# A change to a kernel

A Trainium2 kernel in raw Bass. Each change is traced through the code before it is run; then its result is given, and at the end why.

## The inputs

From the reference program:

~~~python
D_MODEL = 1024
BATCH = 1
SEQ = 2048
DEPTH = 1
DEC_BATCH = 1
DEC_SEQ = 64
PAST_LEN = 4096
CHUNK = 64
D_MIX = D_MODEL
ATTN_HEADS = 8
ATTN_KV_HEADS = 2
HEAD_DIM = 64
ATTN_GROUP = ATTN_HEADS // ATTN_KV_HEADS
ATTN_DIM = ATTN_HEADS * HEAD_DIM
KV_DIM = ATTN_KV_HEADS * HEAD_DIM
WINDOW = 128
GLA_HEADS = 4
GLA_DK = 32
GLA_DV = 64
GLA_KDIM = GLA_HEADS * GLA_DK
GLA_VDIM = GLA_HEADS * GLA_DV
GLA_LOWRANK = 16
GLA_TAU = 16.0
CONV_DIM = D_MIX - ATTN_DIM - GLA_VDIM
CONV_WIDTH = 31
NORM_EPS = 1e-6
NEG_INF = -1e30
IN_SPLITS = (ATTN_DIM, KV_DIM, KV_DIM, ATTN_DIM,
             GLA_KDIM, GLA_KDIM, GLA_VDIM, GLA_VDIM, GLA_LOWRANK,
             CONV_DIM, CONV_DIM, CONV_DIM)
IN_COLS = 2832
kernel_name = 'hybrid_streaming_encoder_step'
_drawn_inputs = setup_inputs
def setup_inputs(seed: int = 0) -> dict:
    key = jax.random.key(seed)
    ks = jax.random.split(key, 24)
    f32 = jnp.float32
    nrm = lambda k, shape, scale: jax.random.normal(k, shape, f32) * scale
    win_rows = min(WINDOW, PAST_LEN)
    return {
        'x_prompt': nrm(ks[0], (BATCH, SEQ, D_MODEL), 1.0),
        'x_sample': nrm(ks[1], (DEC_BATCH, DEC_SEQ, D_MODEL), 1.0),
        'cache_k': nrm(ks[2], (DEPTH, DEC_BATCH, win_rows, ATTN_KV_HEADS, HEAD_DIM), 1.0),
        'cache_v': nrm(ks[3], (DEPTH, DEC_BATCH, win_rows, ATTN_KV_HEADS, HEAD_DIM), 0.5),
        'state_gla': nrm(ks[4], (DEPTH, DEC_BATCH, GLA_HEADS, GLA_DK, GLA_DV), 0.5),
        'state_conv': nrm(ks[5], (DEPTH, DEC_BATCH, CONV_WIDTH - 1, CONV_DIM), 0.5),
        'norm_gain': 1.0 + nrm(ks[6], (DEPTH, D_MODEL), 0.05),
        'w_in': nrm(ks[7], (DEPTH, D_MODEL, IN_COLS), D_MODEL ** -0.5),
        'q_norm_gain': 1.0 + nrm(ks[8], (DEPTH, HEAD_DIM), 0.05),
        'k_norm_gain': 1.0 + nrm(ks[9], (DEPTH, HEAD_DIM), 0.05),
        'attn_sinks': nrm(ks[10], (DEPTH, ATTN_HEADS), 0.5),
        'gla_w_gate_up': nrm(ks[11], (DEPTH, GLA_LOWRANK, GLA_KDIM), GLA_LOWRANK ** -0.5),
        'gla_b_gate': nrm(ks[12], (DEPTH, GLA_KDIM), 0.1),
        'gla_norm_gain': 1.0 + nrm(ks[13], (DEPTH, GLA_DV), 0.05),
        'conv_w': nrm(ks[14], (DEPTH, CONV_WIDTH, CONV_DIM), CONV_WIDTH ** -0.5),
        'conv_b': nrm(ks[15], (DEPTH, CONV_DIM), 0.02),
        'conv_ln_gain': 1.0 + nrm(ks[16], (DEPTH, CONV_DIM), 0.05),
        'conv_ln_bias': nrm(ks[17], (DEPTH, CONV_DIM), 0.02),
        'conv_w_pw': nrm(ks[18], (DEPTH, CONV_DIM, CONV_DIM), CONV_DIM ** -0.5),
        'conv_b_pw': nrm(ks[19], (DEPTH, CONV_DIM), 0.02),
        'w_out': nrm(ks[20], (DEPTH, D_MIX, D_MODEL), D_MIX ** -0.5),
    }
def setup_inputs(seed=0):
    import zlib
    import numpy as np
    out = dict(_drawn_inputs(seed))
    spreads = {}
    factors = {'q_norm_gain': 23.857,
     'attn_sinks': 57.84,
     'gla_norm_gain': 3.987,
     'conv_b': 8.0,
     'conv_ln_gain': 5.26,
     'conv_ln_bias': 28.061,
     'conv_b_pw': 8.0}
    for name, (base, spread) in spreads.items():
        noise = np.random.default_rng([zlib.crc32(name.encode()), seed]).standard_normal(out[name].shape)
        drawn = base * np.exp(spread * noise) if base else spread * noise
        out[name] = __import__('jax').numpy.asarray(drawn.astype(out[name].dtype))
    for name, factor in factors.items():
        out[name] = (out[name] * factor).astype(out[name].dtype)
    return out
~~~

## The kernel

This version passes the check below. Parts that the changes do not touch are left out, as marked.

~~~python
from contextlib import ExitStack
import numpy as np
import concourse.bass as bass
from concourse import mybir
ALU = mybir.AluOpType
ACT = mybir.ActivationFunctionType
AX = mybir.AxisListType
F32 = mybir.dt.float32
F32R = mybir.dt.float32r
BF16 = mybir.dt.bfloat16
U16 = mybir.dt.uint16
U32 = mybir.dt.uint32
P = 128
D = 1024
KT = D // P
SEQ = 2048
DEC = 64
CHUNK = 64
TILES = SEQ // P + 1
LAST = TILES - 1
HEADS, KVH, HD = 8, 2, 64
GROUP = HEADS // KVH
GH, GK, GV, LR = 4, 32, 64, 16
CW = 31
HIST = CW - 1
CD = 256
CJ = CD // P
EPS = 1e-6
NEG = -1e30
ATT = HEADS * HD
AQ, AKV, AG = (0, 512), (512, 256), (768, 512)
GQK, GVC, GGC, GLR = (1280, 256), (1536, 256), (1792, 256), (2048, 16)
CV, CGL, CG = (2064, 256), (2320, 256), (2576, 256)
CHUNKS_A = [[AQ], [AKV], [AG]]
CHUNKS_B = [[GLR, GQK], [GVC, GGC], [CV, CGL], [CG]]
WIDTH_A = [sum(w for _, w in c) for c in CHUNKS_A]
WIDTH_B = [sum(w for _, w in c) for c in CHUNKS_B]
B_GLR, B_Q, B_K, B_V, B_GG, B_CV, B_CGL, B_CG = 0, 16, 144, 272, 528, 784, 1040, 1296
B_COLS = sum(WIDTH_B)
STAGES = 4
INS = ["x_prompt", "x_sample", "cache_k", "cache_v", "state_gla", "state_conv", "norm_gain", "w_in",
       "q_norm_gain", "k_norm_gain", "attn_sinks", "gla_w_gate_up", "gla_b_gate", "gla_norm_gain",
       "conv_w", "conv_b", "conv_ln_gain", "conv_ln_bias", "conv_w_pw", "conv_b_pw", "w_out"]
OUTS = [(1, SEQ, D), (1, DEC, D), (1, 1, P, KVH, HD), (1, 1, P, KVH, HD), (1, 1, GH, GK, GV), (1, 1, HIST, CD),
# ... lines 45 to 51 left out
        self.fixed = isinstance(self.n, int)
    def __add__(self, k):
        return Tile(self.i, self.c + k)
    def real(self):
        return not self.fixed or 0 <= self.n < TILES
def need(eng, sem, count):
    if isinstance(count, int) and count <= 0:
        return
    eng.wait_ge(sem, count)
# ... lines 61 to 63 left out
        width = sum(w for _, w in chunk)
# ... lines 65 to 72 left out
W_OUT = KT * sum(WIDTH_B[:3])
W_COLS = W_OUT + 4 * D
def build(nc, ins, consts, outs):
# ... lines 76 to 79 left out
    def sb(name, shape, dt=F32, ctx=es):
        return ctx.enter_context(nc.sbuf_tensor(name, shape, dt))
    def sem(name):
        return es.enter_context(nc.semaphore(name))
    with es:
# ... lines 85 to 109 left out
        agraw = sb("agraw", [P, 512], F32, ea)
# ... lines 111 to 182 left out
        T = [es.enter_context(nc.psum_tensor(f"T{i}", [P, 512], F32)) for i in range(3)]
        J = [es.enter_context(nc.psum_tensor(f"J{i}", [P, 512], F32)) for i in range(3)]
        S = [es.enter_context(nc.psum_tensor(f"S{i}", [P, 512], F32)) for i in range(2)]
        f = lambda t: t.bitcast(F32)
        def weights(col, width):
            if isinstance(col, tuple):
                return w2hi[:, col[0]:col[0] + width], w2lo[:, col[0]:col[0] + width]
            return whi[:, col:col + width], wlo[:, col:col + width]
# ... lines 191 to 211 left out
                self.out_added = sem(f"out_added_{tag}")
                self.out_stored = [sem(f"out_stored_{tag}{i}") for i in range(2)]
        A, B = Pass("a", CHUNKS_A), Pass("b", CHUNKS_B)
        consts_a, consts_b, zeros_a, zeros_b = sem("consts_a"), sem("consts_b"), sem("zeros_a"), sem("zeros_b")
        zeros_b1, pool_consts = sem("zeros_b1"), sem("pool_consts")
        v_hi, v_lo = sem("v_hi"), sem("v_lo")
        qkT_psum, qkT_taken = sem("qkT_psum"), sem("qkT_taken")
# ... lines 219 to 226 left out
        windows_stored = sem("windows_stored")
# ... lines 228 to 246 left out
        cnT_psum, cl_ready, cth_ready, cs_ready = (sem("cnT_psum"), sem("ln_affine_ready"), sem("conv_tanh"),
                                                  sem("conv_silu"))
        pw_psum, c2_ready, yc_ready, yT_psum = sem("pw_psum"), sem("pw_taken"), sem("conv_y_ready"), sem("yT_psum")
        N_CONSTS_A, N_CONSTS_B = 16 * 8, 16 * (14 + GH)
        def load_weights(eng, ps, first, last):
            for n, (part, k, what, col, width) in list(enumerate(ps.pieces))[first:last]:
                if n >= STAGES:
                    need(eng, ps.wlo, n - STAGES + 1)
                rows = slice(k * P, (k + 1) * P)
                dst = wraw[:, n % STAGES, :]
                if part == "in":
                    at = 0
                    for first, w in what:
                        eng.dma_start(dst[:, at:at + w], io["w_in"][0, rows, first:first + w]).then_inc(
                            ps.raw[n % STAGES], 16)
                        at += w
                else:
                    r0 = (0 if ps is A else 512) + k * P
                    eng.dma_start(dst, io["w_out"][0, r0:r0 + P, what * 512:(what + 1) * 512]).then_inc(
                        ps.raw[n % STAGES], 16)
        def raw_counts(ps):
            count, out = [0] * STAGES, []
            for n, (part, k, what, col, width) in enumerate(ps.pieces):
                count[n % STAGES] += 16 * (len(what) if part == "in" else 1)
                out.append(count[n % STAGES])
            return out
        def split_hi(ps):
            for n, (part, k, what, col, width) in enumerate(ps.pieces):
                nc.scalar.wait_ge(ps.raw[n % STAGES], raw_counts(ps)[n])
                if ps is B and n == 0:
                    nc.scalar.wait_ge(A.projected[2], TILES)
                if ps is B and part == "out" and k == 0 and what == 0:
                    nc.scalar.wait_ge(A.out_psum, 2 * TILES)
                scale = gain[:, k:k + 1] if part == "in" else 1.0
                nc.scalar.activation(weights(col, width)[0], wraw[:, n % STAGES, 0:width], ACT.Copy,
                                     scale=scale).then_inc(ps.whi, 1)
        def split_lo(ps):
            for n, (part, k, what, col, width) in enumerate(ps.pieces):
                nc.vector.wait_ge(ps.whi, n + 1)
                src = wraw[:, n % STAGES, 0:width]
                hi, lo = weights(col, width)
                if part == "in":
                    nc.vector.scalar_tensor_tensor(lo, src, gain[:, k:k + 1], f(hi), ALU.mult,
                                                   ALU.subtract).then_inc(ps.wlo, 1)
                else:
                    nc.vector.tensor_tensor(lo, src, f(hi), ALU.subtract).then_inc(ps.wlo, 1)
        def x_rows(src_p, src_s, t, cols=slice(0, D)):
            if t.fixed and t.n == LAST:
                return src_s[0, 0:DEC, cols], DEC
            return src_p[0, bass.ds(t.n * P, P), cols], P
        def load_x(ps, t):
            need(nc.sync, ps.xn_ready, t.n - 1)
            src, rows = x_rows(io["x_prompt"], io["x_sample"], t)
            nc.sync.dma_start(xin[t.par][0:rows, :], src).then_inc(ps.x_loaded[t.par], 16)
        def load_res(ps, t):
            need(nc.sync, ps.out_stored[t.par], 32 * t.half)
            if ps is A:
                src, rows = x_rows(io["x_prompt"], io["x_sample"], t)
            else:
                src, rows = x_rows(yp, ys, t)
            nc.sync.dma_start(res[t.par][0:rows, :], src).then_inc(ps.res_loaded[t.par], 16)
        def store_out(ps, t):
            for h in range(2):
                need(nc.sync, ps.out_added, 2 * t.n + h + 1)
                dst, rows = x_rows(yp, ys, t, slice(h * 512, (h + 1) * 512))
                nc.sync.dma_start(dst, res[t.par][0:rows, h * 512:(h + 1) * 512]).then_inc(
                    ps.out_stored[t.par], 16)
        def norm_square(ps, t):
            nc.scalar.wait_ge(ps.x_loaded[t.par], 16 * (t.half + 1))
            need(nc.scalar, ps.xT_psum, 2 * t.n)
            nc.scalar.activation(xn[:, :], xin[t.par][:, :], ACT.Square, accum_out=ssum[:, :]).then_inc(
                ps.x_squared, 1)
        def norm_rinv(ps, t):
            nc.gpsimd.wait_ge(ps.x_squared, t.n + 1)
            nc.gpsimd.tensor_tensor(msum[:, :], ssum[:, :], eps_d[:, :], ALU.add).then_inc(ps.x_mean, 1)
            nc.gpsimd.wait_ge(ps.x_mean, t.n + 1)
            nc.gpsimd.tensor_tensor(rinv[:, :], msum[:, :], mhalf[:, 0:1], ALU.pow).then_inc(ps.x_rinv, 1)
        def norm_scale(ps, t):
            nc.vector.wait_ge(ps.x_rinv, t.n + 1)
            nc.vector.tensor_scalar(xn[:, :], xin[t.par][:, :], rinv[:, :], D ** 0.5, ALU.mult,
                                    ALU.mult).then_inc(ps.xn_ready, 1)
        def transpose_x(ps, t, g):
            if g == 0:
                nc.tensor.wait_ge(ps.xn_ready, t.n + 1)
            for j in range(4):
                last = nc.tensor.transpose(T[g][:, j * P:(j + 1) * P], xn[:, (4 * g + j) * P:(4 * g + j + 1) * P],
                                           ident[:, :])
            last.then_inc(ps.xT_psum, 1)
        def split_x_hi(ps, t, g):
            nc.scalar.wait_ge(ps.xT_psum, 2 * t.n + g + 1)
            nc.scalar.activation(xhi[:, 4 * g:4 * g + 4, :], T[g][:, :].rearrange("p (j n) -> p j n", n=P),
                                 ACT.Copy).then_inc(ps.xT_hi, 1)
        def split_x_lo(ps, t, g):
            nc.vector.wait_ge(ps.xT_hi, 2 * t.n + g + 1)
            nc.vector.tensor_tensor(xlo[:, 4 * g:4 * g + 4, :], T[g][:, :].rearrange("p (j n) -> p j n", n=P),
                                    f(xhi[:, 4 * g:4 * g + 4, :]), ALU.subtract).then_inc(ps.xT_lo, 1)
# ... lines 343 to 373 left out
        def over_tiles(eng, body, first=3, last=14):
            for c in range(-2, first):
                body(Tile(0, c))
            with eng.Fori(0, (last - first + 1) // 2) as i:
                body(Tile(i, first))
                body(Tile(i, first + 1))
            for c in range(last + 1, TILES + 1):
                body(Tile(0, c))
        def when(t, *steps):
            for s in steps if t.real() else ():
                s(t)
# ... lines 385 to 387 left out
        def _(sp):
            for dst, src in ((gain[:, :], io["norm_gain"][0].rearrange("(k p) -> p k", p=P)),
                             (ident[:, :], ident_d)):
                sp.dma_start(dst, src).then_inc(consts_a, 16)
            load_x(A, Tile(0, 0))
            load_x(A, Tile(0, 1))
            for dst, src in ((bias[:, :, :], bias_d.bitcast(BF16)),
                             (qkgain[:, 0, :], io["q_norm_gain"].partition_broadcast(P)),
                             (qkgain[:, 1, :], io["k_norm_gain"].partition_broadcast(P)),
                             (sinks[:, :], io["attn_sinks"].partition_broadcast(P)),
                             (ckv[:, 0, :], io["cache_k"][0, 0].rearrange("w h d -> w (h d)")),
                             (ckv[:, 1, :], io["cache_v"][0, 0].rearrange("w h d -> w (h d)"))):
                sp.dma_start(dst, src).then_inc(consts_a, 16)
            load_weights(sp, A, 0, len(A.pieces))
            for src, dst in ((io["cache_k"], sk_o), (io["cache_v"], sv_o)):
                sp.dma_start(dst[0, 0, 0:DEC], src[0, 0, DEC:P]).then_inc(windows_stored, 16)
            def body_a(t):
                if t.fixed and t.n == -2:
                    return
                if (t + 3).real():
                    load_x(A, t + 3)
                if t.real():
                    load_res(A, t)
                if t.fixed and t.n == LAST - 2:
                    load_weights(sp, B, 0, STAGES)
                if t.fixed and t.n + 1 in (LAST - 1, LAST):
                    rows = P if t.n + 1 == LAST - 1 else DEC
                    k_dst, v_dst = (pk_o, pv_o) if rows == P else (sk_o, sv_o)
                    sp.wait_ge(n_step, 5 * (t.n + 2))
                    sp.dma_start(k_dst[0, 0, P - rows:P].rearrange("w h d -> w (h d)"),
                                 qkn[0:rows, 512:640]).then_inc(windows_stored, 16)
                    sp.dma_start(v_dst[0, 0, P - rows:P].rearrange("w h d -> w (h d)"),
                                 raw[0:rows, 640:768]).then_inc(windows_stored, 16)
                if (t + -1).real():
                    store_out(A, t + -1)
            over_tiles(sp, body_a, 3, 12)
            load_weights(sp, B, STAGES, len(B.pieces))
            for i in range(2):
                sp.wait_ge(A.out_stored[i], 32 * ((TILES + 1 - i) // 2))
            sp.wait_ge(windows_stored, 16 * 6)
            sp.wait_ge(pass_a_done, 4)
            for i in range(2):
                load_x(B, Tile(0, i))
            for dst, src in ((tri[:, :, :], tri_d), (mask[:, :], mask_d.bitcast(U32)),
                             (wup[0:LR, :], io["gla_w_gate_up"][0]), (wup[LR:LR + 1, :], io["gla_b_gate"]),
                             (glagain[:, :], io["gla_norm_gain"].partition_broadcast(P)),
# ... lines 434 to 447 left out
            def body_b(t):
                if t.fixed and t.n == -2:
                    return
                if (t + 3).real():
                    load_x(B, t + 3)
                if t.real():
                    load_res(B, t)
                if t.fixed and t.n in (LAST - 1, LAST):
                    end, dst = (P, pc_o) if t.n == LAST - 1 else (DEC, sc_o)
                    sp.wait_ge(u_ready, t.n + 1)
                    sp.dma_start(dst[0, 0], u[end - HIST:end, :]).then_inc(u_stored, 16)
                    st, dst = (stp, ps_o) if t.n == LAST - 1 else (sts, ss_o)
                    sp.wait_ge(g_state, t.n + 1)
                    for h in range(GH):
                        sp.dma_start(dst[0, 0, h], st[h * GK:(h + 1) * GK, h * GV:(h + 1) * GV]).then_inc(
                            states_stored, 16)
                if (t + -1).real():
                    store_out(B, t + -1)
# ... lines 466 to 468 left out
            sp.wait_ge(states_stored, 16 * 8)
            sp.wait_ge(u_stored, 16 * 2)
        @block.gpsimd
        def _(pool):
            for buf, value in ((mhalf, -0.5), (eps_d, D * EPS), (eps_h, HD * EPS), (eps_1, EPS)):
                nc.gpsimd.memset(buf[:, :], value).then_inc(pool_consts, 1)
            pool.wait_ge(pool_consts, 4)
            norm_rinv(A, Tile(0, 0))
            def body_a(t):
                n = t + 1
                if n.real():
                    pool.wait_ge(n_step, 5 * n.n + 2)
                    nc.gpsimd.tensor_tensor(qms[:, :], qss[:, :], eps_h[:, 0:10], ALU.add).then_inc(
                        n_mean, 1)
                    pool.wait_ge(n_mean, n.n + 1)
                    nc.gpsimd.tensor_tensor(qr[:, :], qms[:, :], mhalf[:, 0:10], ALU.pow).then_inc(n_rinv, 1)
                if not (t.fixed and t.n == -2):
                    when(t + 2, lambda n: norm_rinv(A, n))
            over_tiles(pool, body_a)
            pool.sem_inc(pass_a_done, 1)
            pool.wait_ge(pass_a_done, 4)
            nc.gpsimd.memset(sts[:, :], 0.0).then_inc(zeros_b1, 1)
            for buf in (stp, asb):
                nc.gpsimd.memset(buf[:, :], 0.0).then_inc(zeros_b, 1)
            nc.gpsimd.memset(qbd[:, :, :], 0.0).then_inc(zeros_b, 1)
            nc.gpsimd.memset(glr1[:, LR:LR + 1], 1.0).then_inc(zeros_b, 1)
            def body_b(t):
                if t.real():
                    pool.wait_ge(go_ss, t.n + 1)
                    nc.gpsimd.tensor_tensor(oms[:, :], oss[:, :], eps_h[:, 0:GH], ALU.add).then_inc(
                        go_ms, 1)
                    pool.wait_ge(go_ms, t.n + 1)
                    nc.gpsimd.tensor_tensor(orr[:, :], oms[:, :], mhalf[:, 0:GH], ALU.pow).then_inc(go_r, 1)
                    pool.wait_ge(bn_step, 2 * t.n + 2)
                    nc.gpsimd.tensor_tensor(mve[:, :], mv[:, 1:2], eps_1[:, :], ALU.add).then_inc(ln_mean, 1)
                    pool.wait_ge(ln_mean, t.n + 1)
                    nc.gpsimd.tensor_tensor(rs[:, :], mve[:, :], mhalf[:, 0:1], ALU.pow).then_inc(ln_r, 1)
                when(t + 2, lambda n: norm_rinv(B, n))
            over_tiles(pool, body_b)
        @block.scalar
        def _(act):
            act.wait_ge(consts_a, N_CONSTS_A)
            norm_square(A, Tile(0, 0))
            split_hi(A)
            def body_a(t):
                t1 = t + 1
                if t.real():
                    need(act, o_psum, 2 * t.n)
                    act.wait_ge(A.taken[1], t.n + 1)
                    nc.scalar.activation(vcat[t.par][:, :, 0:HD], raw[:, 640:768].rearrange("p (h d) -> p h d", d=HD),
                                         ACT.Copy).then_inc(v_hi, 1)
                    if t.fixed and t.n == LAST:
                        cache_hi(act)
                if t1.real():
                    split_x_hi(A, t1, 0)
                    split_x_hi(A, t1, 1)
                if t.real():
                    for n in range(3):
                        act.wait_ge(qkT_psum, 3 * t.n + n + 1)
                        src = (T[2], T[0], T[1])[n][:, :].rearrange("p (a b) -> p a b", b=P)
                        if n < 2:
                            dst = qT[:, 4 * n:4 * n + 4, :]
                        else:
                            dst = kT[:, :, :, t.par * P:(t.par + 1) * P].rearrange("p h o n -> p (h o) n")
                        nc.scalar.activation(dst, src, ACT.Copy).then_inc(qkT_taken, 1)
                    act.wait_ge(gate_psum, t.n + 1)
                    need(act, gate_ready, t.n)
                    nc.scalar.activation(gth[:, :], T[2][:, :], ACT.Tanh, scale=0.5).then_inc(gate_tanh, 1)
                if t1.real():
                    act.wait_ge(A.projected[0], t1.n + 1)
                    need(act, n_step, 5 * t1.n)
                    nc.scalar.activation(raw[:, 0:512], J[0][:, :], ACT.Copy).then_inc(A.taken[0], 1)
                if t.real():
                    for n in range(4):
# ... lines 543 to 549 left out
                if t1.real():
                    act.wait_ge(A.projected[1], t1.n + 1)
                    need(act, v_lo, t1.n)
                    if t1.fixed and t1.n == LAST:
                        act.wait_ge(windows_stored, 16 * 4)
                    nc.scalar.activation(raw[:, 512:768], J[1][:, 0:256], ACT.Copy).then_inc(A.taken[1], 1)
                    act.wait_ge(A.projected[2], t1.n + 1)
                    nc.scalar.activation(agraw[:, :], J[2][:, :], ACT.Copy).then_inc(A.taken[2], 1)
                    act.wait_ge(n_step, 5 * t1.n + 5)
                    nc.scalar.activation(qcat[:, :, 0:HD], qkn[:, 0:512].rearrange("p (h d) -> p h d", d=HD),
                                         ACT.Copy).then_inc(n_hi, 1)
                    kn = qkn[:, 512:640].rearrange("p (h d) -> p h d", d=HD)
                    for o in range(2):
                        nc.scalar.activation(kcat[:, :, o, o * HD:(o + 1) * HD], kn, ACT.Copy).then_inc(n_hi, 1)
                if t.real():
                    def pT_hi(k):
                        act.wait_ge(pt_psum, 4 * t.n + k + 1)
                        nc.scalar.activation(pthi[:, k % 2, :], T[k % 3][:, :], ACT.Copy).then_inc(pt_hi, 1)
                    def o_low_half(g):
                        act.wait_ge(o_psum, 2 * t.n + g + 1)
                        need(act, o_sum, 4 * t.n + 2 * g)
                        nc.scalar.activation(olo[:, :], S[g][HD:P, :], ACT.Copy).then_inc(o_low, 1)
                    def y_hi_half(g):
                        act.wait_ge(y_gated, 2 * t.n + g + 1)
                        need(act, A.out_psum, 2 * t.n)
                        nc.scalar.activation(yhi[:, 2 * g:2 * g + 2, :], osum[:, 2 * g:2 * g + 2, :],
                                             ACT.Copy).then_inc(A.y_hi, 1)
                    pT_hi(0)
                    pT_hi(1)
                    o_low_half(0)
                    pT_hi(2)
                    pT_hi(3)
                    y_hi_half(0)
                    o_low_half(1)
                    y_hi_half(1)
                if not (t.fixed and t.n == -2):
                    when(t + 2, lambda n: norm_square(A, n))
            def cache_hi(act):
                for o in range(2):
                    nc.scalar.activation(ckcat[:, :, o, o * HD:(o + 1) * HD],
                                         ckv[:, 0, :].rearrange("p (h d) -> p h d", d=HD), ACT.Copy).then_inc(c_hi, 1)
                nc.scalar.activation(vcat[1][:, :, 0:HD], ckv[:, 1, :].rearrange("p (h d) -> p h d", d=HD),
                                     ACT.Copy).then_inc(c_hi, 1)
                act.wait_ge(c_psum, 1)
                nc.scalar.activation(kT[:, :, :, P:2 * P].rearrange("p h o n -> p (h o) n"),
                                     T[0][:, :].rearrange("p (a b) -> p a b", b=P), ACT.Copy).then_inc(c_taken, 1)
            over_tiles(act, body_a)
            act.sem_inc(pass_a_done, 1)
            split_hi(B)
            act.wait_ge(pass_a_done, 4)
            norm_square(B, Tile(0, 0))
            act.wait_ge(consts_b, N_CONSTS_B)
            act.wait_ge(zeros_b, 4)
            def body_b(t):
                t1 = t + 1
                r = braw[t.par]
                if t.real():
                    act.wait_ge(lr_psum, t.n + 1)
                    nc.scalar.activation(glrT[:, :], T[2][0:LR + 1, 0:P], ACT.Copy).then_inc(lr_T, 1)
                if t1.real():
                    split_x_hi(B, t1, 0)
                    split_x_hi(B, t1, 1)
                if t.real():
                    act.wait_ge(uT_psum, t.n + 1)
                    nc.scalar.activation(ub[t.par][:, :, HIST:], T[2][:, 0:CD].rearrange("p (j n) -> p j n", n=P),
                                         ACT.Copy).then_inc(uT_taken, 1)
                    act.wait_ge(z_parts, 2 * t.n + 2)
                    nc.scalar.activation(ez[:, :], az[:, :], ACT.Exp).then_inc(z_exp, 1)
# ... lines 618 to 649 left out
                if t1.real():
                    need(act, gates_ready, 2 * t1.n)
                    act.wait_ge(B.taken[3], t1.n + 1)
                    nc.scalar.activation(thc[:, :], braw[t1.par][:, B_CGL:B_CGL + 512], ACT.Tanh,
                                         scale=0.5).then_inc(th_ready, 1)
                if t.real():
                    act.wait_ge(yT_psum, t.n + 1)
                    nc.scalar.activation(yhi[:, :, :], T[1][:, :].rearrange("p (j n) -> p j n", n=P),
                                         ACT.Copy).then_inc(B.y_hi, 1)
                if not (t.fixed and t.n == -2):
                    when(t + 2, lambda n: norm_square(B, n))
            over_tiles(act, body_b)
        @block.vector
        def _(dve):
            for i in range(1):
                nc.vector.memset(f(vcat[1][:, :, :]), 0.0).then_inc(zeros_a, 1)
                nc.vector.memset(f(kT[:, :, :, P:2 * P]), 0.0).then_inc(zeros_a, 1)
                nc.vector.memset(sc[:, :, P:2 * P], NEG).then_inc(zeros_a, 1)
            dve.wait_ge(consts_a, N_CONSTS_A)
            norm_scale(A, Tile(0, 0))
            split_lo(A)
            def body_a(t):
                t1 = t + 1
                if t.real():
# ... lines 674 to 684 left out
                if t1.real():
                    split_x_lo(A, t1, 0)
                    split_x_lo(A, t1, 1)
                if t.real():
                    need(dve, pt_psum, 4 * t.n)
                    dve.wait_ge(s_psum, 4 * t.n + 1)
                    dve.wait_ge(gate_tanh, t.n + 1)
# ... lines 692 to 706 left out
                                                ALU.mult).then_inc(s_neg, 1)
                    dve.wait_ge(s_neg, 4 * t.n + 4)
                    nc.vector.tensor_tensor(sdif[:, :], sinks[:, :], nmx[:, :], ALU.add).then_inc(s_diff, 1)
                    dve.wait_ge(s_exp, 4 * t.n + 4)
                    dve.wait_ge(s_esink, t.n + 1)
                    nc.vector.tensor_tensor(den[:, :], esum[:, :], esink[:, :], ALU.add).then_inc(s_den, 1)
                    dve.wait_ge(s_den, t.n + 1)
# ... lines 714 to 741 left out
                    for o in range(2):
                        nc.vector.tensor_tensor(kcat[:, :, o, (1 - o) * HD:(2 - o) * HD], heads(qkn[:, 512:640]),
                                                f(kcat[:, :, o, o * HD:(o + 1) * HD]), ALU.subtract).then_inc(n_lo, 1)
                def pT_lo(k):
                    dve.wait_ge(pt_hi, 4 * t.n + k + 1)
                    nc.vector.tensor_tensor(ptlo[:, k % 2, :], T[k % 3][:, :], f(pthi[:, k % 2, :]),
                                            ALU.subtract).then_inc(pt_lo, 1)
                def y_half(g):
                    dve.wait_ge(o_low, 2 * t.n + g + 1)
                    for e in range(2):
                        pick = lambda b: b.rearrange("p (j e n) -> p j e n", e=2, n=P)[:, :, e, :]
                        nc.vector.tensor_tensor(osum[e * HD:(e + 1) * HD, 2 * g:2 * g + 2, :],
                                                pick(S[g][0:HD, :]), pick(olo[:, :]), ALU.add).then_inc(o_sum, 1)
                    dve.wait_ge(o_sum, 4 * t.n + 2 * g + 2)
                    nc.vector.scalar_tensor_tensor(osum[:, 2 * g:2 * g + 2, :], osum[:, 2 * g:2 * g + 2, :], 0.5,
                                                   gth[:, 256 * g:256 * g + 256].rearrange("p (j n) -> p j n", n=P),
                                                   ALU.mult, ALU.mult).then_inc(y_gated, 1)
                def y_lo_half(g):
                    dve.wait_ge(A.y_hi, 2 * t.n + g + 1)
                    nc.vector.tensor_tensor(ylo[:, 2 * g:2 * g + 2, :], osum[:, 2 * g:2 * g + 2, :],
                                            f(yhi[:, 2 * g:2 * g + 2, :]), ALU.subtract).then_inc(A.y_lo, 1)
# ... lines 763 to 774 left out
                    y_lo_half(0)
                    y_half(1)
                    y_lo_half(1)
                if not (t.fixed and t.n == -2):
                    when(t + 2, lambda n: norm_scale(A, n))
            over_tiles(dve, body_a)
            dve.sem_inc(pass_a_done, 1)
            split_lo(B)
            dve.wait_ge(pass_a_done, 4)
            norm_scale(B, Tile(0, 0))
            dve.wait_ge(consts_b, N_CONSTS_B)
            dve.wait_ge(zeros_b, 4)
            def body_b(t):
                t1 = t + 1
                r = braw[t.par]
                st = sts if t.fixed and t.n == LAST else stp
                if t1.real():
                    split_x_lo(B, t1, 0)
                    split_x_lo(B, t1, 1)
                if t.real():
                    dve.wait_ge(z_psum, t.n + 1)
                    nc.vector.tensor_scalar(zm[:, :], S[0][:, 0:P], 0.0, None, ALU.min).then_inc(z_parts, 1)
                    dve.wait_ge(z_parts, 2 * t.n + 1)
# ... lines 798 to 808 left out
                    dve.wait_ge(uT_taken, t.n + 1)
                    dve.wait_ge(hist_ready, t.n + 1)
                    conv(t, 0, 8)
                    dve.wait_ge(cum_exp, 2 * t.n + 2)
                    scale = GK ** -0.5
                    q, k = r[:, B_Q:B_Q + P], r[:, B_K:B_K + P]
                    nc.vector.scalar_tensor_tensor(qt[:, :], q, scale, ex[:, 0, :], ALU.mult, ALU.mult).then_inc(
# ... lines 816 to 893 left out
                    dve.wait_ge(B.y_hi, t.n + 1)
                    nc.vector.tensor_tensor(ylo[:, :, :], T[1][:, :].rearrange("p (j n) -> p j n", n=P),
                                            f(yhi[:, :, :]), ALU.subtract).then_inc(B.y_lo, 1)
                if not (t.fixed and t.n == -2):
                    when(t + 2, lambda n: norm_scale(B, n))
            def conv(t, a, b):
                for n in range(a, b):
                    tap, j = n // CJ, n % CJ
                    src = ub[t.par][:, j, tap:tap + P]
                    w = convw[:, j, tap:tap + 1]
                    if tap == 0:
                        nc.vector.tensor_scalar(acc[:, j, :], src, w, convp[:, 0, j:j + 1], ALU.mult,
                                                ALU.add).then_inc(conv_step, 1)
                    else:
                        dve.wait_ge(conv_step, 2 * CW * t.n + n - 1)
                        nc.vector.scalar_tensor_tensor(acc[:, j, :], src, w, acc[:, j, :], ALU.mult,
                                                       ALU.add).then_inc(conv_step, 1)
            over_tiles(dve, body_b)
        @block.tensor
        def _(pe):
            pe.wait_ge(consts_a, N_CONSTS_A)
            pe.wait_ge(zeros_a, 3)
            def body_a(t):
                t1 = t + 1
                if t1.real():
                    need(pe, pt_lo, 4 * t.n)
                    transpose_x(A, t1, 0)
                    transpose_x(A, t1, 1)
# ... lines 922 to 1010 left out
            over_tiles(pe, body_a)
            pe.sem_inc(pass_a_done, 1)
            pe.wait_ge(pass_a_done, 4)
            pe.wait_ge(consts_b, N_CONSTS_B)
            pe.wait_ge(zeros_b, 4)
            def body_b(t):
                t1 = t + 1
                r = braw[t.par]
                st = sts if t.fixed and t.n == LAST else stp
                if t.real():
                    pe.wait_ge(lr_taken, t.n + 1)
                    need(pe, go_n, 2 * t.n)
                    nc.tensor.transpose(T[2][0:LR + 1, 0:P], glr1[:, :], ident[:, :]).then_inc(lr_psum, 1)
# ... lines 1024 to 1136 left out
def kernel(**inputs):
# ... lines 1138 to 1141 left out
    for name in INS:
        a = np.ascontiguousarray(inputs[name])
        arrays[f"in_{name}"] = a
        ins.append(nc.dram_tensor(f"in_{name}", a.shape, mybir.dt.from_np(a.dtype), kind="ExternalInput").ap())
    for n, a in enumerate(shape_constants()):
        a = np.ascontiguousarray(a)
        arrays[f"const_{n}"] = a
        consts.append(nc.dram_tensor(f"const_{n}", a.shape, mybir.dt.from_np(a.dtype), kind="ExternalInput").ap())
    outs = [nc.dram_tensor(f"out_{n}", shape, F32, kind="ExternalOutput").ap() for n, shape in enumerate(OUTS)]
# ... lines 1151 to 1154 left out
~~~

## The check

Each version is built for the chip and then run in the instruction-level simulator with its race detector on. The run must end, and the outputs must be finite and agree with the reference within bounds. A version can fail by a data race, a semaphore race, a deadlock, NaN or inf, wrong values, a read of memory that it has not written, or a refusal by the build. The simulator fills memory that was never written with NaN and refuses most reads of bytes that still belong to an earlier tile. The race detector takes semaphore waits and drains, with what follows from them, as order. Queue order serves between TensorE's matmuls and transposes, except in the row-tile case below; on another engine it does not order a compute instruction's write after an earlier compute instruction's read, whatever the distance. It also counts as data races, when nothing orders them, two engines on one PSUM bank and 32-partition quadrant, reads included; two matmuls from different row tiles of one tiling mode into one bank and quadrant; and two Pool instructions in which different Q7 cores both read or both write the same 16 partitions, the cores being counted from each operand's start partition. A wait on an engine's compute instruction covers its earlier compute instructions. Most reads of SBUF or PSUM bytes last written under another tensor's name are refused, padding included.

## Change 1, to the kernel above

~~~diff
--- before.py
+++ after.py
@@ -212,6 +212,7 @@
                 self.out_added = sem(f"out_added_{tag}")
                 self.out_stored = [sem(f"out_stored_{tag}{i}") for i in range(2)]
         A, B = Pass("a", CHUNKS_A), Pass("b", CHUNKS_B)
+        first_consts = sem("first_consts")
         consts_a, consts_b, zeros_a, zeros_b = sem("consts_a"), sem("consts_b"), sem("zeros_a"), sem("zeros_b")
         zeros_b1, pool_consts = sem("zeros_b1"), sem("pool_consts")
         v_hi, v_lo = sem("v_hi"), sem("v_lo")
@@ -247,7 +248,8 @@
         cnT_psum, cl_ready, cth_ready, cs_ready = (sem("cnT_psum"), sem("ln_affine_ready"), sem("conv_tanh"),
                                                   sem("conv_silu"))
         pw_psum, c2_ready, yc_ready, yT_psum = sem("pw_psum"), sem("pw_taken"), sem("conv_y_ready"), sem("yT_psum")
-        N_CONSTS_A, N_CONSTS_B = 16 * 8, 16 * (14 + GH)
+        N_CONSTS_A, N_CONSTS_B = 16 * 6, 16 * (14 + GH)
+        B_16, B_17 = 2 * KT, 3 * KT
         def load_weights(eng, ps, first, last):
             for n, (part, k, what, col, width) in list(enumerate(ps.pieces))[first:last]:
                 if n >= STAGES:
@@ -270,18 +272,20 @@
                 count[n % STAGES] += 16 * (len(what) if part == "in" else 1)
                 out.append(count[n % STAGES])
             return out
-        def split_hi(ps):
-            for n, (part, k, what, col, width) in enumerate(ps.pieces):
+        def split_hi(ps, a, b):
+            for n, (part, k, what, col, width) in list(enumerate(ps.pieces))[a:b]:
                 nc.scalar.wait_ge(ps.raw[n % STAGES], raw_counts(ps)[n])
                 if ps is B and n == 0:
                     nc.scalar.wait_ge(A.projected[2], TILES)
+                if ps is B and n == 3 * KT:
+                    nc.scalar.wait_ge(windows_stored, 16 * 6)
                 if ps is B and part == "out" and k == 0 and what == 0:
                     nc.scalar.wait_ge(A.out_psum, 2 * TILES)
                 scale = gain[:, k:k + 1] if part == "in" else 1.0
                 nc.scalar.activation(weights(col, width)[0], wraw[:, n % STAGES, 0:width], ACT.Copy,
                                      scale=scale).then_inc(ps.whi, 1)
-        def split_lo(ps):
-            for n, (part, k, what, col, width) in enumerate(ps.pieces):
+        def split_lo(ps, a, b):
+            for n, (part, k, what, col, width) in list(enumerate(ps.pieces))[a:b]:
                 nc.vector.wait_ge(ps.whi, n + 1)
                 src = wraw[:, n % STAGES, 0:width]
                 hi, lo = weights(col, width)
@@ -388,9 +392,11 @@
         def _(sp):
             for dst, src in ((gain[:, :], io["norm_gain"][0].rearrange("(k p) -> p k", p=P)),
                              (ident[:, :], ident_d)):
-                sp.dma_start(dst, src).then_inc(consts_a, 16)
+                sp.dma_start(dst, src).then_inc(first_consts, 16)
             load_x(A, Tile(0, 0))
+            load_weights(sp, A, 0, STAGES)
             load_x(A, Tile(0, 1))
+            load_weights(sp, A, STAGES, KT)
             for dst, src in ((bias[:, :, :], bias_d.bitcast(BF16)),
                              (qkgain[:, 0, :], io["q_norm_gain"].partition_broadcast(P)),
                              (qkgain[:, 1, :], io["k_norm_gain"].partition_broadcast(P)),
@@ -398,7 +404,7 @@
                              (ckv[:, 0, :], io["cache_k"][0, 0].rearrange("w h d -> w (h d)")),
                              (ckv[:, 1, :], io["cache_v"][0, 0].rearrange("w h d -> w (h d)"))):
                 sp.dma_start(dst, src).then_inc(consts_a, 16)
-            load_weights(sp, A, 0, len(A.pieces))
+            load_weights(sp, A, KT, 3 * KT)
             for src, dst in ((io["cache_k"], sk_o), (io["cache_v"], sv_o)):
                 sp.dma_start(dst[0, 0, 0:DEC], src[0, 0, DEC:P]).then_inc(windows_stored, 16)
             def body_a(t):
@@ -408,8 +414,15 @@
                     load_x(A, t + 3)
                 if t.real():
                     load_res(A, t)
-                if t.fixed and t.n == LAST - 2:
-                    load_weights(sp, B, 0, STAGES)
+                if t.fixed and t.n == 0:
+                    load_weights(sp, A, 3 * KT, len(A.pieces))
+                if t.fixed and t.n == TILES:
+                    sp.wait_ge(A.xn_ready, TILES)
+                    for i in range(2):
+                        load_x(B, Tile(0, i))
+                for at, first, last in ((LAST - 2, 0, STAGES), (LAST, STAGES, B_16), (TILES, B_16, B_17 + STAGES)):
+                    if t.fixed and t.n == at:
+                        load_weights(sp, B, first, last)
                 if t.fixed and t.n + 1 in (LAST - 1, LAST):
                     rows = P if t.n + 1 == LAST - 1 else DEC
                     k_dst, v_dst = (pk_o, pv_o) if rows == P else (sk_o, sv_o)
@@ -421,13 +434,11 @@
                 if (t + -1).real():
                     store_out(A, t + -1)
             over_tiles(sp, body_a, 3, 12)
-            load_weights(sp, B, STAGES, len(B.pieces))
+            load_weights(sp, B, B_17 + STAGES, 4 * KT)
             for i in range(2):
                 sp.wait_ge(A.out_stored[i], 32 * ((TILES + 1 - i) // 2))
             sp.wait_ge(windows_stored, 16 * 6)
             sp.wait_ge(pass_a_done, 4)
-            for i in range(2):
-                load_x(B, Tile(0, i))
             for dst, src in ((tri[:, :, :], tri_d), (mask[:, :], mask_d.bitcast(U32)),
                              (wup[0:LR, :], io["gla_w_gate_up"][0]), (wup[LR:LR + 1, :], io["gla_b_gate"]),
                              (glagain[:, :], io["gla_norm_gain"].partition_broadcast(P)),
@@ -452,6 +463,8 @@
                     load_x(B, t + 3)
                 if t.real():
                     load_res(B, t)
+                if t.fixed and t.n == 0:
+                    load_weights(sp, B, 4 * KT, len(B.pieces))
                 if t.fixed and t.n in (LAST - 1, LAST):
                     end, dst = (P, pc_o) if t.n == LAST - 1 else (DEC, sc_o)
                     sp.wait_ge(u_ready, t.n + 1)
@@ -475,6 +488,8 @@
             pool.wait_ge(pool_consts, 4)
             norm_rinv(A, Tile(0, 0))
             def body_a(t):
+                if not (t.fixed and t.n == -2):
+                    when(t + 2, lambda n: norm_rinv(A, n))
                 n = t + 1
                 if n.real():
                     pool.wait_ge(n_step, 5 * n.n + 2)
@@ -482,10 +497,9 @@
                         n_mean, 1)
                     pool.wait_ge(n_mean, n.n + 1)
                     nc.gpsimd.tensor_tensor(qr[:, :], qms[:, :], mhalf[:, 0:10], ALU.pow).then_inc(n_rinv, 1)
-                if not (t.fixed and t.n == -2):
-                    when(t + 2, lambda n: norm_rinv(A, n))
             over_tiles(pool, body_a)
             pool.sem_inc(pass_a_done, 1)
+            norm_rinv(B, Tile(0, 0))
             pool.wait_ge(pass_a_done, 4)
             nc.gpsimd.memset(sts[:, :], 0.0).then_inc(zeros_b1, 1)
             for buf in (stp, asb):
@@ -493,6 +507,8 @@
             nc.gpsimd.memset(qbd[:, :, :], 0.0).then_inc(zeros_b, 1)
             nc.gpsimd.memset(glr1[:, LR:LR + 1], 1.0).then_inc(zeros_b, 1)
             def body_b(t):
+                if not (t.fixed and t.n == -2):
+                    when(t + 2, lambda n: norm_rinv(B, n))
                 if t.real():
                     pool.wait_ge(go_ss, t.n + 1)
                     nc.gpsimd.tensor_tensor(oms[:, :], oss[:, :], eps_h[:, 0:GH], ALU.add).then_inc(
@@ -503,13 +519,12 @@
                     nc.gpsimd.tensor_tensor(mve[:, :], mv[:, 1:2], eps_1[:, :], ALU.add).then_inc(ln_mean, 1)
                     pool.wait_ge(ln_mean, t.n + 1)
                     nc.gpsimd.tensor_tensor(rs[:, :], mve[:, :], mhalf[:, 0:1], ALU.pow).then_inc(ln_r, 1)
-                when(t + 2, lambda n: norm_rinv(B, n))
             over_tiles(pool, body_b)
         @block.scalar
         def _(act):
-            act.wait_ge(consts_a, N_CONSTS_A)
+            act.wait_ge(first_consts, 32)
             norm_square(A, Tile(0, 0))
-            split_hi(A)
+            split_hi(A, 0, KT)
             def body_a(t):
                 t1 = t + 1
                 if t.real():
@@ -522,6 +537,8 @@
                 if t1.real():
                     split_x_hi(A, t1, 0)
                     split_x_hi(A, t1, 1)
+                if t.fixed and t.n == -1:
+                    split_hi(A, KT, 3 * KT)
                 if t.real():
                     for n in range(3):
                         act.wait_ge(qkT_psum, 3 * t.n + n + 1)
@@ -534,6 +551,10 @@
                     act.wait_ge(gate_psum, t.n + 1)
                     need(act, gate_ready, t.n)
                     nc.scalar.activation(gth[:, :], T[2][:, :], ACT.Tanh, scale=0.5).then_inc(gate_tanh, 1)
+                if not (t.fixed and t.n == -2):
+                    when(t + 2, lambda n: norm_square(A, n))
+                if t.fixed and t.n == 0:
+                    split_hi(A, 3 * KT, len(A.pieces))
                 if t1.real():
                     act.wait_ge(A.projected[0], t1.n + 1)
                     need(act, n_step, 5 * t1.n)
@@ -553,14 +574,14 @@
                     if t1.fixed and t1.n == LAST:
                         act.wait_ge(windows_stored, 16 * 4)
                     nc.scalar.activation(raw[:, 512:768], J[1][:, 0:256], ACT.Copy).then_inc(A.taken[1], 1)
-                    act.wait_ge(A.projected[2], t1.n + 1)
-                    nc.scalar.activation(agraw[:, :], J[2][:, :], ACT.Copy).then_inc(A.taken[2], 1)
                     act.wait_ge(n_step, 5 * t1.n + 5)
                     nc.scalar.activation(qcat[:, :, 0:HD], qkn[:, 0:512].rearrange("p (h d) -> p h d", d=HD),
                                          ACT.Copy).then_inc(n_hi, 1)
                     kn = qkn[:, 512:640].rearrange("p (h d) -> p h d", d=HD)
                     for o in range(2):
                         nc.scalar.activation(kcat[:, :, o, o * HD:(o + 1) * HD], kn, ACT.Copy).then_inc(n_hi, 1)
+                if t.fixed and t.n == LAST:
+                    split_hi(B, 0, KT)
                 if t.real():
                     def pT_hi(k):
                         act.wait_ge(pt_psum, 4 * t.n + k + 1)
@@ -576,14 +597,22 @@
                                              ACT.Copy).then_inc(A.y_hi, 1)
                     pT_hi(0)
                     pT_hi(1)
+                if t1.real():
+                    act.wait_ge(A.projected[2], t1.n + 1)
+                    nc.scalar.activation(agraw[:, :], J[2][:, :], ACT.Copy).then_inc(A.taken[2], 1)
+                if t.real():
                     o_low_half(0)
                     pT_hi(2)
                     pT_hi(3)
                     y_hi_half(0)
                     o_low_half(1)
                     y_hi_half(1)
-                if not (t.fixed and t.n == -2):
-                    when(t + 2, lambda n: norm_square(A, n))
+                if t.fixed and t.n == LAST:
+                    split_hi(B, KT, B_16)
+                if t.fixed and t.n == TILES:
+                    nc.scalar.wait_ge(A.xT_psum, 2 * TILES)
+                    norm_square(B, Tile(0, 0))
+                    split_hi(B, B_16, B_17)
             def cache_hi(act):
                 for o in range(2):
                     nc.scalar.activation(ckcat[:, :, o, o * HD:(o + 1) * HD],
@@ -595,20 +624,23 @@
                                      T[0][:, :].rearrange("p (a b) -> p a b", b=P), ACT.Copy).then_inc(c_taken, 1)
             over_tiles(act, body_a)
             act.sem_inc(pass_a_done, 1)
-            split_hi(B)
             act.wait_ge(pass_a_done, 4)
-            norm_square(B, Tile(0, 0))
-            act.wait_ge(consts_b, N_CONSTS_B)
-            act.wait_ge(zeros_b, 4)
             def body_b(t):
                 t1 = t + 1
                 r = braw[t.par]
+                if t.fixed and t.n == 0:
+                    act.wait_ge(consts_b, N_CONSTS_B)
+                    act.wait_ge(zeros_b, 4)
                 if t.real():
                     act.wait_ge(lr_psum, t.n + 1)
                     nc.scalar.activation(glrT[:, :], T[2][0:LR + 1, 0:P], ACT.Copy).then_inc(lr_T, 1)
                 if t1.real():
                     split_x_hi(B, t1, 0)
                     split_x_hi(B, t1, 1)
+                if t.fixed and t.n == -1:
+                    split_hi(B, 3 * KT, 4 * KT)
+                if not (t.fixed and t.n == -2):
+                    when(t + 2, lambda n: norm_square(B, n))
                 if t.real():
                     act.wait_ge(uT_psum, t.n + 1)
                     nc.scalar.activation(ub[t.par][:, :, HIST:], T[2][:, 0:CD].rearrange("p (j n) -> p j n", n=P),
@@ -656,8 +688,8 @@
                     act.wait_ge(yT_psum, t.n + 1)
                     nc.scalar.activation(yhi[:, :, :], T[1][:, :].rearrange("p (j n) -> p j n", n=P),
                                          ACT.Copy).then_inc(B.y_hi, 1)
-                if not (t.fixed and t.n == -2):
-                    when(t + 2, lambda n: norm_square(B, n))
+                if t.fixed and t.n == 0:
+                    split_hi(B, 4 * KT, len(B.pieces))
             over_tiles(act, body_b)
         @block.vector
         def _(dve):
@@ -665,9 +697,9 @@
                 nc.vector.memset(f(vcat[1][:, :, :]), 0.0).then_inc(zeros_a, 1)
                 nc.vector.memset(f(kT[:, :, :, P:2 * P]), 0.0).then_inc(zeros_a, 1)
                 nc.vector.memset(sc[:, :, P:2 * P], NEG).then_inc(zeros_a, 1)
-            dve.wait_ge(consts_a, N_CONSTS_A)
+            dve.wait_ge(first_consts, 32)
             norm_scale(A, Tile(0, 0))
-            split_lo(A)
+            split_lo(A, 0, KT)
             def body_a(t):
                 t1 = t + 1
                 if t.real():
@@ -685,6 +717,9 @@
                 if t1.real():
                     split_x_lo(A, t1, 0)
                     split_x_lo(A, t1, 1)
+                if t.fixed and t.n == -1:
+                    split_lo(A, KT, 3 * KT)
+                    dve.wait_ge(consts_a, N_CONSTS_A)
                 if t.real():
                     need(dve, pt_psum, 4 * t.n)
                     dve.wait_ge(s_psum, 4 * t.n + 1)
@@ -707,6 +742,11 @@
                                                 ALU.mult).then_inc(s_neg, 1)
                     dve.wait_ge(s_neg, 4 * t.n + 4)
                     nc.vector.tensor_tensor(sdif[:, :], sinks[:, :], nmx[:, :], ALU.add).then_inc(s_diff, 1)
+                if not (t.fixed and t.n == -2):
+                    when(t + 2, lambda n: norm_scale(A, n))
+                if t.fixed and t.n == 0:
+                    split_lo(A, 3 * KT, len(A.pieces))
+                if t.real():
                     dve.wait_ge(s_exp, 4 * t.n + 4)
                     dve.wait_ge(s_esink, t.n + 1)
                     nc.vector.tensor_tensor(den[:, :], esum[:, :], esink[:, :], ALU.add).then_inc(s_den, 1)
@@ -742,6 +782,8 @@
                     for o in range(2):
                         nc.vector.tensor_tensor(kcat[:, :, o, (1 - o) * HD:(2 - o) * HD], heads(qkn[:, 512:640]),
                                                 f(kcat[:, :, o, o * HD:(o + 1) * HD]), ALU.subtract).then_inc(n_lo, 1)
+                if t.fixed and t.n == LAST:
+                    split_lo(B, 0, KT)
                 def pT_lo(k):
                     dve.wait_ge(pt_hi, 4 * t.n + k + 1)
                     nc.vector.tensor_tensor(ptlo[:, k % 2, :], T[k % 3][:, :], f(pthi[:, k % 2, :]),
@@ -775,15 +817,14 @@
                     y_lo_half(0)
                     y_half(1)
                     y_lo_half(1)
-                if not (t.fixed and t.n == -2):
-                    when(t + 2, lambda n: norm_scale(A, n))
+                if t.fixed and t.n == LAST:
+                    split_lo(B, KT, B_16)
+                if t.fixed and t.n == TILES:
+                    norm_scale(B, Tile(0, 0))
+                    split_lo(B, B_16, B_17)
             over_tiles(dve, body_a)
             dve.sem_inc(pass_a_done, 1)
-            split_lo(B)
             dve.wait_ge(pass_a_done, 4)
-            norm_scale(B, Tile(0, 0))
-            dve.wait_ge(consts_b, N_CONSTS_B)
-            dve.wait_ge(zeros_b, 4)
             def body_b(t):
                 t1 = t + 1
                 r = braw[t.par]
@@ -791,6 +832,11 @@
                 if t1.real():
                     split_x_lo(B, t1, 0)
                     split_x_lo(B, t1, 1)
+                if t.fixed and t.n == -1:
+                    split_lo(B, 3 * KT, 4 * KT)
+                if t.fixed and t.n == 0:
+                    dve.wait_ge(consts_b, N_CONSTS_B)
+                    dve.wait_ge(zeros_b, 4)
                 if t.real():
                     dve.wait_ge(z_psum, t.n + 1)
                     nc.vector.tensor_scalar(zm[:, :], S[0][:, 0:P], 0.0, None, ALU.min).then_inc(z_parts, 1)
@@ -809,6 +855,9 @@
                     dve.wait_ge(uT_taken, t.n + 1)
                     dve.wait_ge(hist_ready, t.n + 1)
                     conv(t, 0, 8)
+                if not (t.fixed and t.n == -2):
+                    when(t + 2, lambda n: norm_scale(B, n))
+                if t.real():
                     dve.wait_ge(cum_exp, 2 * t.n + 2)
                     scale = GK ** -0.5
                     q, k = r[:, B_Q:B_Q + P], r[:, B_K:B_K + P]
@@ -894,8 +943,8 @@
                     dve.wait_ge(B.y_hi, t.n + 1)
                     nc.vector.tensor_tensor(ylo[:, :, :], T[1][:, :].rearrange("p (j n) -> p j n", n=P),
                                             f(yhi[:, :, :]), ALU.subtract).then_inc(B.y_lo, 1)
-                if not (t.fixed and t.n == -2):
-                    when(t + 2, lambda n: norm_scale(B, n))
+                if t.fixed and t.n == 0:
+                    split_lo(B, 4 * KT, len(B.pieces))
             def conv(t, a, b):
                 for n in range(a, b):
                     tap, j = n // CJ, n % CJ
@@ -911,10 +960,11 @@
             over_tiles(dve, body_b)
         @block.tensor
         def _(pe):
-            pe.wait_ge(consts_a, N_CONSTS_A)
-            pe.wait_ge(zeros_a, 3)
+            pe.wait_ge(first_consts, 32)
             def body_a(t):
                 t1 = t + 1
+                if t.fixed and t.n == 0:
+                    pe.wait_ge(zeros_a, 3)
                 if t1.real():
                     need(pe, pt_lo, 4 * t.n)
                     transpose_x(A, t1, 0)
@@ -1011,12 +1061,13 @@
             over_tiles(pe, body_a)
             pe.sem_inc(pass_a_done, 1)
             pe.wait_ge(pass_a_done, 4)
-            pe.wait_ge(consts_b, N_CONSTS_B)
-            pe.wait_ge(zeros_b, 4)
             def body_b(t):
                 t1 = t + 1
                 r = braw[t.par]
                 st = sts if t.fixed and t.n == LAST else stp
+                if t.fixed and t.n == 0:
+                    pe.wait_ge(consts_b, N_CONSTS_B)
+                    pe.wait_ge(zeros_b, 4)
                 if t.real():
                     pe.wait_ge(lr_taken, t.n + 1)
                     need(pe, go_n, 2 * t.n)
~~~

### Trace

1. Hunks in the diff's order.
 - `first_consts` is added. `N_CONSTS_A` goes from 128 to 96; `B_16`, `B_17` are 16 and 24.
 - `split_hi` and `split_lo` take a range. B piece 24 gains a wait on `windows_stored` 96.
 - SP: `gain` and `ident` count on `first_consts`. A pieces load 0-3, 4-7, 8-23, and the rest at t=0. B pieces load at t=14, 16, 17, after the loop, and at t=0 of pass B. B's first x tiles load at t=17.
 - Pool: `norm_rinv` moves to the head of each body, with B tile 0 before the pass wait.
 - ACT and DVE: splits are spread through bodies, `norm_square`/`norm_scale` move earlier, the `agraw` copy moves behind `pT_hi(1)`, and the `consts_b`/`zeros_b` waits move to t=0.
 - PE: waits `first_consts`; `zeros_a`, `consts_b` and `zeros_b` move to t=0.

2. Do the constant counts agree? SP sends two DMAs to `first_consts`, giving 32, and six to `consts_a`, giving 96. Both waits ask for full sums. `gain` and `ident` are covered on ACT, DVE and PE.

3. Who uses the other six before a wait? DVE waits 96 at t=-1, after `split_lo(A, KT, 3 * KT)` and before its norm steps of tile 0. ACT's `act.wait_ge(n_step, 5 * t1.n + 5)` and its later score work follow DVE instructions issued after that wait. `cache_hi` reads `ckv` at t=16, far behind. PE sees normalized q and k only through the same chain. `sinks` is read by DVE itself.

4. Pass A start, by hand. SP loads x0, weights 0-3, x1, then pieces 4-7 as `wlo` reaches 1 to 4. ACT squares tile 0, Pool makes `rinv`, DVE scales, and both split 0-7. PE transposes tile 0 with `first_consts` alone. At t=-1 ACT and DVE split pieces 8-23 after the x split; SP feeds those before its loop and needs `wlo` up to 20. No engine in that ring waits on a later SP step. x1 is already requested, so `norm_square(A, 1)` proceeds.

5. Body t=0. SP does `load_x` 3 (`xn_ready` 2, from DVE's t=-1), then pieces 24-31 with `wlo` 21 to 28. Those beyond 27 need DVE's split inside body 0. Before it DVE needs `norm_scale(A, 2)`, whose x tile was issued at SP's t=-1. ACT's split sits behind `norm_square(A, 2)`, which needs `xT_psum` 4, the transposes of tile 1. SP holds nothing these need.

6. Does moving the norm early overwrite `xn`, `ssum` or `rinv`? At t=7, `norm_square` of tile 9 waits `need(nc.scalar, ps.xT_psum, 2 * t.n)`, 18: both transposes of tile 8 ended, hence its scale and `rinv` use. Pool writes `rinv` for 9 only after `x_squared` 10. At the end, t=14 handles tile 16. The chain holds at each trip, and `xin` refills wait `xn_ready`.

7. Can Pool's new order block? At t it first waits `x_squared` t+3, then `n_step` of t+1. ACT issues that square before its own `n_step` wait, and DVE's scale needs only `norm_rinv`. The old B call at t=-2 is replaced by one outside the loop, so tile 0 is counted once.

8. `agraw` now follows `pT_hi(1)`. Its old content was consumed at ACT's earlier `act.wait_ge(gate_psum, t.n + 1)`. Might PE wait `taken[2]` before its first two pT transposes, making a cycle? PE's `body_a` is left out, so that is not decided on the page.

9. Is `wraw` overwritten by B pieces 0-3 at t=14, which wait on no `wlo`? SP's body 14 passed `load_x` of tile 17? That tile is not real. Correction: body 13 loads tile 16 with `xn_ready` 15, and body 14 itself follows it. That DVE instruction is behind A's last `split_lo` in body 0, and a wait covers earlier instructions; each `split_lo` also waited for the ACT read. The refill is ordered.

10. End of pass A. At t=16 ACT waits `A.projected[2]` 17 before piece 0; tile 16 was projected in body 15, so A's input weights are finished. DVE follows through `whi`. SP loads 4-15 with `wlo` 1 to 12, met by DVE's two splits in body 16; `store_out` of tile 15 comes after, which those splits do not need by any printed line. Output weights begin at `W_OUT` = 8*1296 = 10368 and keep their `A.out_psum` wait.

11. t=17. SP waits `xn_ready` 17, then overwrites `xin`. That scale followed Pool and ACT's square, so both readers are done. ACT waits `xT_psum` 34 before writing `xn`, Pool computes `rinv` after its loop, DVE scales, and pieces 16-23 split. SP's 24-27 need `wlo` 21 to 24, which body 17 gives. Pool runs `norm_rinv(B, Tile(0, 0))` before waiting on `pass_a_done`, so no ring forms.

12. Removed waits at the head of pass B: `consts_b` also implied that the window and output stores of A had ended. What is written at t=-1 now? ACT meets `windows_stored` 96 at piece 24, before its B takes; DVE's split of piece 24 waits that `whi`. `res` stays under `out_stored` waits in `load_res` and SP's own end-of-pass wait. The four memsets are needed from t=0, where ACT, DVE and PE wait `zeros_b`; the `glr1` memset touches only column 16. Who reads constants at t=-1 in unprinted lines cannot be told.

13. SP's pieces 28-31 need `wlo` 25 to 28, from body_b t=-1 on ACT and DVE. Neither needs `consts_b` there, and PE transposes without it, so SP reaches its constant loads and t=0 unblocks. Pieces 32-39 at t=0 have the same shape: the splits stand at the end of body 0, and x tile 2 was issued at t=-1.

14. Who holds PE until weights are split? Formerly all splits of a pass preceded `split_x_lo` of tile 0, so order came through `xT_lo`. Now pieces 8-23 follow it, and B's 32-39 follow `y_lo` of tile 0. PE thus needs its own `wlo` waits in `project`, which is left out. If absent, B would result; the printed lines do not show it.

15. Weighing: every printed ring advances and every printed buffer reuse has an ordering wait. The riskiest new access is `xin`/`xn` for B tile 0 inside pass A, closed by `sp.wait_ge(A.xn_ready, TILES)` and `nc.scalar.wait_ge(A.xT_psum, 2 * TILES)`. The residual doubt is the unprinted PE waits on `wlo` and `taken[2]`. A pass is forecast.

Verdict before the run: it passes the check (chance of passing: 71 in 100).

### Result

The version passed the check.

## Why change 1 passed

A near version deadlocked:

~~~text
DeadlockException: Deadlock detected!
simulate(): machine quiescent with 36 timeline(s) still parked — deadlock:
  core 0 I-1414: parked on SemWait { wait: SyncWait { sync_type: semaphore, id: 135, ant_name: Some("x_loaded_b0"), wait_mode: sem_ge_imm, wait_value: Some(16), wait_reg: None }, receive_overhead_ns: 8 }
  core 0 I-2655: parked on SemWait { wait: SyncWait { sync_type: semaphore, id: 139, ant_name: Some("x_rinv_b"), wait_mode: sem_ge_imm, wait_value: Some(1), wait_reg: None }, receive_overhead_ns: 7 }
[cut]
~~~

From that version to this one:

~~~diff
--- before.py
+++ after.py
@@ -417,11 +417,11 @@
                 if t.fixed and t.n == 0:
                     load_weights(sp, A, 3 * KT, len(A.pieces))
-                for at, first, last in ((LAST - 2, 0, STAGES), (LAST, STAGES, B_16), (TILES, B_16, B_17 + STAGES)):
-                    if t.fixed and t.n == at:
-                        load_weights(sp, B, first, last)
                 if t.fixed and t.n == TILES:
                     sp.wait_ge(A.xn_ready, TILES)
                     for i in range(2):
                         load_x(B, Tile(0, i))
+                for at, first, last in ((LAST - 2, 0, STAGES), (LAST, STAGES, B_16), (TILES, B_16, B_17 + STAGES)):
+                    if t.fixed and t.n == at:
+                        load_weights(sp, B, first, last)
                 if t.fixed and t.n + 1 in (LAST - 1, LAST):
                     rows = P if t.n + 1 == LAST - 1 else DEC
~~~

The riskiest place is SP's body at t=17. There SP must issue B's first x tile before it asks for B pieces 20 and up.

After body 16 `B.wlo` can reach 16 at most. Pieces 16-19 need 13 to 16 and go through; piece 20 needs 17, by `need(eng, ps.wlo, n - STAGES + 1)`. That split stands on ACT behind `norm_square(B, Tile(0, 0))`, and on DVE behind `norm_scale(B, Tile(0, 0))`. The square waits 16 on B's `x_loaded[0]`.

In this version `load_x(B, Tile(0, i))` stands before the weight loop, so the square runs, Pool makes `rinv`, DVE scales, and the splits lift `wlo`.

The near version swapped the blocks. SP stuck at piece 20 with the x load behind it: SP waits on DVE's split, DVE through Pool on ACT's square, and ACT on SP's x load, which is a cycle. The message fits: I-1414 is parked on `x_loaded_b0` 16 (likely ACT's square), I-2655 on `x_rinv_b` 1 (likely DVE's scale). SP's own wait is not in the printed part.

The deciding rule, that an engine blocked on a wait does not reach its later instructions, rests on the code and this message.

On a chip. No chip run of this version is shown, and a pass in the simulator leaves that open.

The trace in hindsight. The forecast was right. Step 11 came nearest: it put the x load first and found that every wait at t=17 is met. It recounted only "SP's 24-27 need wlo 21 to 24" and skipped pieces 20-23, which need 17 to 20 and depend on splits behind the x load. So the order of the two SP blocks was never named as what prevents a ring, and step 15 chose the overwrite of `xin`/`xn` as the risk instead.

Steps 8 and 14 left doubts on unprinted PE lines, the waits on `taken[2]` and `wlo`; the pass settles for the simulator that neither fails. Step 12's doubt about constants read at t=-1 is settled likewise.

To carry over. When loads that wait for a staging ring to drain are moved on an issuing queue, find the first load whose count exceeds what is already met, and check that everything the freeing engines wait on is issued before it.
